# A change to a kernel

A Trainium2 kernel in Tile. Each change is traced through the code before it is run; then its result is given, and at the end why.

## The inputs

From the reference program:

~~~python
D_MODEL = 2048
BATCH = 1
SEQ = 256
DEPTH = 1
N_MIXERS = 4
MEM_LEN = 256
RMS_EPS = 1e-6
NEG = -1e30
BIG = 1e30
SSD_EXPAND = 2
SSD_D_INNER = SSD_EXPAND * D_MODEL
SSD_HEAD_DIM = 64
SSD_N_HEADS = SSD_D_INNER // SSD_HEAD_DIM
SSD_N_GROUPS = 8
SSD_HPG = SSD_N_HEADS // SSD_N_GROUPS
SSD_D_STATE = 128
SSD_CONV = 4
SSD_CHUNK = 128
SSD_CONV_DIM = SSD_D_INNER + 2 * SSD_N_GROUPS * SSD_D_STATE
SSD_IN_DIM = SSD_D_INNER + SSD_CONV_DIM + SSD_N_HEADS
NSA_HEAD_DIM = 128
NSA_N_HEADS = D_MODEL // NSA_HEAD_DIM
NSA_KV_GROUPS = 4
NSA_HPG = NSA_N_HEADS // NSA_KV_GROUPS
NSA_KV_DIM = NSA_KV_GROUPS * NSA_HEAD_DIM
NSA_CMP_BLOCK = 32
NSA_CMP_STRIDE = 16
NSA_CMP_HIDDEN = 256
NSA_SLC_BLOCK = 64
NSA_TOPK = 16
NSA_N_LOCAL = 2
NSA_WINDOW = 512
NSA_Q_BLOCK = 64
NSA_WIN_Q_BLOCK = 128
NSA_IN_DIM = NSA_N_HEADS * NSA_HEAD_DIM + 6 * NSA_KV_DIM + 3 * NSA_N_HEADS
SGU_CHUNK = 128
SGU_WIDTH = 2 * D_MODEL
SGU_GROUPS = 8
SGU_GROUP_DIM = SGU_WIDTH // SGU_GROUPS
XA_HEADS = 4
~~~

The reference program's inputs, by name, type and shape:

~~~text
x: float32 [1, 256, 2048]
mem: float32 [1, 256, 2048]
norm_pre: float32 [1, 3, 2048]
norm_post: float32 [1, 3, 2048]
norm_mem: float32 [1, 2048]
ssd_w_in: float32 [1, 2048, 10304]
ssd_conv_w: float32 [1, 4, 6144]
ssd_conv_b: float32 [1, 6144]
ssd_dt_bias: float32 [1, 64]
ssd_a_log: float32 [1, 64]
ssd_d: float32 [1, 64]
ssd_norm_g: float32 [1, 4096]
ssd_w_out: float32 [1, 4096, 2048]
nsa_w_in: float32 [0, 2048, 5168]
nsa_cmp_pos: float32 [0, 2, 32, 128]
nsa_cmp_w1: float32 [0, 2, 4096, 256]
nsa_cmp_w2: float32 [0, 2, 256, 128]
nsa_w_out: float32 [0, 2048, 2048]
sgu_w_in: float32 [0, 2048, 8192]
sgu_b_in: float32 [0, 8192]
sgu_ln_g: float32 [0, 4096]
sgu_w_spatial: float32 [0, 8, 128, 128]
sgu_b_spatial: float32 [0, 8, 128]
sgu_w_out: float32 [0, 4096, 2048]
pool_w_in: float32 [0, 2048, 2048]
pool_w_group: float32 [0, 4, 512, 512]
pool_scale: float32 [0, 4, 512]
pool_w_out: float32 [0, 2048, 2048]
xa_w_q: float32 [1, 2048, 512]
xa_w_kv: float32 [1, 2048, 1024]
xa_w_o: float32 [1, 512, 2048]
ffn_w_up: float32 [1, 2048, 11264]
ffn_conv_w: float32 [1, 3, 11264]
ffn_conv_b: float32 [1, 11264]
ffn_w_down: float32 [1, 5632, 2048]
~~~

## The kernel

This version passes the check below.

~~~python
from contextlib import ExitStack, nullcontext
import concourse.bass as bass
import concourse.tile as tile
from concourse import mybir
from concourse._compat import with_exitstack
F32 = mybir.dt.float32
FR = mybir.dt.float32r
I32 = mybir.dt.int32
AF = mybir.ActivationFunctionType
OP = mybir.AluOpType
T = 256
DM = 2048
KD = DM // 128
DI = 4096
NH = 64
NG = 8
NP = DI // 128
XH = 4
FH = 5632
NF = FH // 128
EPS = 1e-6
SETS = ((0, 15), (15, 30), (30, 44))
GS = 16
PV = {}
_o = 0
for _n, _w in (("pre", 3 * KD), ("post", 3 * KD), ("gmem", KD), ("cw", 48 * 4), ("cb", 48), ("ng", NP),
               ("dsk", NP), ("fw", 2 * NF * 3), ("fb", 2 * NF), ("dtb", 1)):
    PV[_n] = _o
    _o += _w
PVN = _o
RAW_BUFS, SPLIT_BUFS = 3, 4
class Slot:
    def __init__(self):
        self.lanes, self.pe, self.early, self.late, self.tail, self.opener = [], {}, [], [], [], None
@with_exitstack
def hybrid_layer_kernel(ctx, tc, xT, memT, pvd, alog, w_dt, w_in, w_kv, w_q, w_out, w_o, w_up, w_dn, out):
    nc = tc.nc
    V, S, P, PE = nc.vector, nc.scalar, nc.gpsimd, nc.tensor
    consts = ctx.enter_context(tc.tile_pool(name="consts", bufs=1))
    rawp = ctx.enter_context(tc.tile_pool(name="raw", bufs=RAW_BUFS))
    splitp = ctx.enter_context(tc.tile_pool(name="split", bufs=SPLIT_BUFS))
    psum = ctx.enter_context(tc.tile_pool(name="psum", bufs=1, space=bass.MemoryType.PSUM))
    dram = ctx.enter_context(tc.tile_pool(name="dram", bufs=1, space=bass.MemoryType.DRAM))
    pv = consts.tile([128, PVN], F32, name="pv")
    H = consts.tile([128, KD, 2 * T], FR, name="H")
    G = consts.tile([128, GS, 2 * T], FR, name="G")
    m = consts.tile([128, KD, T], F32, name="m")
    jp = consts.tile([128, 128], I32, name="jp")
    ident = consts.tile([128, 128], F32, name="ident")
    tri = consts.tile([128, 128], F32, name="tri")
    after = consts.tile([128, 128], F32, name="after")
    fold = consts.tile([128, 64], F32, name="fold")
    ones = consts.tile([128, 1], F32, name="ones")
    mhalf = consts.tile([128, 2], F32, name="mhalf")
    ry = consts.tile([128, 2], F32, name="ry")
    def col(name, j):
        return pv[:, PV[name] + j:PV[name] + j + 1]
    chunks, hi_t, lo_t, raw_t = [], {}, {}, {}
    state = {"dma": 0, "hi": 0, "lo": 0, "limit": 0}
    def issue_dma(c):
        src, n = chunks[c][:2]
        raw_t[c] = rawp.tile([128, 2048], F32, name="raw")
        nc.sync.dma_start(raw_t[c][:, :n], src)
    def dma_upto(c):
        while state["dma"] < min(c, len(chunks)):
            issue_dma(state["dma"])
            state["dma"] += 1
    def span(c, h):
        return h * 1024, min(chunks[c][1], (h + 1) * 1024)
    def split_hi(c, h):
        kind = chunks[c][2]
        if kind == "dt":
            if h == 0:
                hi = splitp.tile([128, 1024], FR, name="hi")
                lo = splitp.tile([128, 1024], FR, name="lo")
                hi_t[c, 0], lo_t[c, 0] = hi, lo
                r = raw_t[c][:, :1024].rearrange("p (k n) -> p k n", n=64)
                for t, q in ((hi, 0), (lo, 8)):
                    S.activation(t.rearrange("p (k a n) -> p k a n", a=2, n=64)[:, :, 0], r[:, q:q + 8], AF.Copy)
            return
        a, b = span(c, h)
        hi_t[c, h] = splitp.tile([128, 1024], FR, name="hi")
        S.activation(hi_t[c, h][:, :b - a], raw_t[c][:, a:b], AF.Copy)
    def split_lo(c, h):
        kind = chunks[c][2]
        if kind == "dt":
            if h == 0:
                r = raw_t[c][:, :1024].rearrange("p (k n) -> p k n", n=64)
                for t, q in ((hi_t[c, 0], 0), (lo_t[c, 0], 8)):
                    t4 = t.rearrange("p (k a n) -> p k a n", a=2, n=64)
                    V.tensor_tensor(t4[:, :, 1], r[:, q:q + 8], t4[:, :, 0].bitcast(F32), op=OP.subtract)
            return
        a, b = span(c, h)
        lo_t[c, h] = splitp.tile([128, 1024], FR, name="lo")
        V.tensor_tensor(lo_t[c, h][:, :b - a], raw_t[c][:, a:b], hi_t[c, h][:, :b - a].bitcast(F32),
                        op=OP.subtract)
    def hi_upto(e):
        while state["hi"] < min(e, 2 * len(chunks)):
            c, h = divmod(state["hi"], 2)
            dma_upto(c + 1)
            split_hi(c, h)
            state["hi"] += 1
    def split_upto(e):
        while state["lo"] < min(e, 2 * len(chunks)):
            c, h = divmod(state["lo"], 2)
            hi_upto(state["lo"] + 1)
            split_lo(c, h)
            state["lo"] += 1
            if h == 1:
                dma_upto(c + 1 + RAW_BUFS)
    def fill():
        if state["lo"] < state["hi"]:
            split_upto(state["lo"] + 1)
        hi_upto(min(state["hi"] + 1, state["limit"]))
        step()
    bg = []
    def step(n=1):
        while bg and n:
            if next(bg[0], bg) is bg:
                bg.pop(0)
            else:
                n -= 1
    def run(fn, *args):
        g = fn(*args)
        if hasattr(g, "__next__"):
            for _ in g:
                fill()
    def w_part(c, k, which):
        h, k = divmod(k, 8)
        return (hi_t if which == 0 else lo_t)[c, h][:, k * 128:(k + 1) * 128]
    slots = []
    def new_chunk(src, n, kind="w"):
        chunks.append((src, n, kind))
        return len(chunks) - 1
    def slot():
        slots.append(Slot())
        return len(slots) - 1
    hooked = {}
    def sl(i):
        return hooked.setdefault(i, Slot())
    def add_block(src, n, mov, post, lane_of=None):
        s = slot() if lane_of is None else lane_of
        c = new_chunk(src, n)
        slots[s].lanes.append((c, 0, mov, post, None))
        return s
    def mm3(ps, whi, wlo, xhi, xlo, start, stop):
        PE.matmul(ps, whi, xhi, start=start, stop=False)
        PE.matmul(ps, whi, xlo, start=False, stop=False)
        PE.matmul(ps, wlo, xhi, start=False, stop=stop)
    def hilo(dst, src, scale=None):
        hi, lo = dst
        if scale is None:
            S.activation(hi, src, AF.Copy)
            yield
            V.tensor_tensor(lo, src, hi.bitcast(F32), op=OP.subtract)
        else:
            S.activation(hi, src, AF.Copy, scale=scale)
            yield
            V.scalar_tensor_tensor(lo, src, scale, hi.bitcast(F32), op0=OP.mult, op1=OP.subtract)
    def now(g):
        for _ in g:
            pass
    def halves(t):
        return t[:, 0:T], t[:, T:2 * T]
    class Norm:
        def __init__(self, pool, dim, prior=None, keep=None, name="rb"):
            self.pool, self.dim, self.prior, self.keep, self.name, self.n = pool, dim, prior, keep, name, 0
        def add(self, sq, eng=None, last=False):
            if self.n == 0:
                self.accs = [sq]
            elif last:
                self.accs.append(sq)
            else:
                (eng or V).tensor_tensor(self.accs[0], self.accs[0], sq, op=OP.add)
            self.n += 1
        def split(self):
            self.accs = [self.accs[0][:, 0], self.accs[0][:, 1]]
        def pe1(self):
            ps = psum.tile([128, 512], F32, name="ms", bufs=2)
            for t in range(2):
                for i, a in enumerate(self.accs):
                    PE.matmul(ps[:, t:t + 1], a[:, t * 128:(t + 1) * 128], ones, start=(i == 0),
                              stop=(i == len(self.accs) - 1))
            v = self.pool.tile([128, 2], F32, name="nv", bufs=2)
            r = self.keep if self.keep is not None else self.pool.tile([128, 2], F32, name="nr", bufs=2)
            if self.prior is None:
                V.tensor_scalar(v, ps[:, 0:2], 1.0 / self.dim, EPS, op0=OP.mult, op1=OP.add)
            else:
                q = self.prior
                V.scalar_tensor_tensor(v, ps[:, 0:2], 1.0 / self.dim, q, op0=OP.mult, op1=OP.mult)
                V.tensor_tensor(v, v, q, op=OP.mult)
                V.tensor_scalar(v, v, EPS, None, op0=OP.add)
            P.tensor_tensor(r, v, mhalf, op=OP.pow)
            if self.prior is not None:
                P.tensor_tensor(r, r, self.prior, op=OP.mult)
            self.r = r
        def pe2(self, copy=True):
            ps = psum.tile([128, 512], F32, name="ms", bufs=2)
            for t in range(2):
                PE.transpose(ps[:, t * 128:(t + 1) * 128], self.r[:, t:t + 1].to_broadcast([128, 128]), ident)
            self.wide = ps[:, :T]
            if copy:
                self.rbc = self.pool.tile([128, T], F32, name=self.name, bufs=1 if self.name != "rb" else 2)
                V.tensor_copy(self.rbc, ps[:, :T])
    nc.scalar.dma_start(pv, pvd)
    P.iota(jp, pattern=[[1, 128]], base=0, channel_multiplier=-1)
    V.memset(ones, 1.0)
    V.memset(mhalf, -0.5)
    def make_consts():
        V.tensor_scalar(ident, jp, 0.0, None, op0=OP.is_equal)
        V.tensor_scalar(tri, jp, 0.0, None, op0=OP.is_ge)
        V.tensor_scalar(after, jp, 0.0, None, op0=OP.is_lt)
        V.tensor_tensor(fold, ident[:, 0:64], ident[:, 64:128], op=OP.add)
    phA = ExitStack()
    wA = phA.enter_context(tc.tile_pool(name="wA", bufs=1))
    B = {}
    movG = [G[:, k] for k in range(GS)]
    movH = [H[:, k] for k in range(KD)]
    x_norm = Norm(wA, DM, name="rx")
    def load_t(dst, src, j):
        nc.sync.dma_start(dst[:, 4 * j:4 * j + 4], src[:, 4 * j:4 * j + 4])
    def pair(k, t=None):
        return (m if t is None else t)[:, 2 * k:2 * k + 2]
    def x_sq(j):
        sq = wA.tile([128, 2, T], F32, name="rows" if j else "xacc", bufs=4 if j else 1)
        S.activation(sq, pair(j), AF.Square)
        x_norm.add(sq)
    def x_scaled(ps):
        t = wA.tile([128, T], F32, name="ev", bufs=2)
        V.tensor_tensor(t, ps[:, :T], x_norm.rbc, op=OP.mult)
        return t
    def behind(x):
        return tc.issue_after(x.ins) if x is not None else nullcontext()
    def x_h(j):
        def fn():
            for k in range(2 * j, 2 * j + 2):
                now(hilo(halves(H[:, k]), m[:, k], col("pre", k)))
        return fn
    def wide(rbc):
        return rbc[:, None, :].to_broadcast([128, 2, T])
    dtt = wA.tile([128, 2, NH], F32, name="dtt", bufs=1)
    acs = wA.tile([128, 2, NH], F32, name="acs", bufs=1)
    nrem = wA.tile([128, NH], F32, name="rem", bufs=1)
    nega = wA.tile([128, NH], F32, name="nega", bufs=1)
    rows_d = dram.tile([NH, T], F32, name="rows_d")
    def dt_mm(c):
        def fn(ps, k):
            w = (hi_t if k < 8 else lo_t)[c, 0][:, (k % 8) * 128:(k % 8 + 1) * 128]
            PE.matmul(ps[:, :T], w, H[:, k, 0:T], start=(k == 0), stop=False)
            PE.matmul(ps[:, :T], w, H[:, k, T:], start=False, stop=(k == KD - 1))
        return fn
    def dt_post(ps):
        t = wA.tile([128, T], F32, name="u", bufs=3)
        S.activation(t, x_scaled(ps), AF.Identity, bias=col("dtb", 0))
        B["dtT"] = t
    def dt2():
        ps = psum.tile([128, 512], F32, name="ms", bufs=2)
        for t in range(2):
            PE.matmul(ps[:, t * NH:(t + 1) * NH], B["dtT"][:, t * 128:(t + 1) * 128], fold, start=True, stop=True)
        n = 2 * NH
        w = wA.tile([128, 768], F32, name="dtw", bufs=1)
        x, a, e, z, z2, p = (w[:, i * n:(i + 1) * n] for i in range(6))
        S.activation(x, ps[:, :n], AF.Copy)
        S.activation(nega, nega, AF.Exp)
        yield
        V.scalar_tensor_tensor(a, x, -1.0, x, op0=OP.mult, op1=OP.min)
        S.activation(e, a, AF.Exp)
        yield
        V.tensor_scalar(a, e, 2.0, None, op0=OP.add)
        V.reciprocal(p, a)
        yield
        V.tensor_tensor(z, e, p, op=OP.mult)
        V.tensor_tensor(z2, z, z, op=OP.mult)
        yield
        V.tensor_scalar(p, z2, 2.0 / 15, None, op0=OP.mult)
        for i in (13, 11, 9, 7, 5, 3):
            V.scalar_tensor_tensor(p, p, 2.0 / i, z2, op0=OP.add, op1=OP.mult)
        V.scalar_tensor_tensor(p, p, 2.0, z, op0=OP.add, op1=OP.mult)
        yield
        dt = dtt.rearrange("p a b -> p (a b)")
        V.scalar_tensor_tensor(dt, x, 0.0, p, op0=OP.max, op1=OP.add)
        B["a"] = a
        for t in range(2):
            V.scalar_tensor_tensor(a[:, t * NH:(t + 1) * NH], dtt[:, t], -1.0, nega, op0=OP.mult, op1=OP.mult)
    def dt3():
        a = B["a"]
        ps = psum.tile([128, 512], F32, name="ms", bufs=2)
        for t in range(2):
            PE.matmul(ps[:, t * NH:(t + 1) * NH], tri, a[:, t * NH:(t + 1) * NH], start=True, stop=True)
        PE.matmul(ps[:, 2 * NH:3 * NH], after, a[:, :NH], start=True, stop=True)
        V.tensor_copy(acs.rearrange("p a b -> p (a b)"), ps[:, :2 * NH])
        S.activation(nrem, ps[:, 2 * NH:3 * NH], AF.Copy, scale=-1.0)
    def dt4():
        ps = psum.tile([128, 512], F32, name="ms", bufs=2)
        for t in range(2):
            PE.transpose(ps[0:64, t * 128:(t + 1) * 128], acs[:, t], ident)
        r = wA.tile([64, T], F32, name="rowt", bufs=1)
        S.activation(r, ps[0:64, :T], AF.Copy)
        nc.sync.dma_start(rows_d, r)
    ssd_norm = Norm(wA, DI, keep=ry)
    def conv(ps, blk, dst):
        u = wA.tile([128, T], F32, name="u", bufs=3)
        ps = x_scaled(ps)
        w = PV["cw"] + 4 * blk
        S.activation(u, ps[:, :T], AF.Identity, bias=col("cb", blk), scale=pv[:, w + 3:w + 4])
        yield
        for j in (2, 1, 0):
            d = 3 - j
            V.scalar_tensor_tensor(u[:, d:], ps[:, :T - d], pv[:, w + j:w + j + 1], u[:, d:],
                                   op0=OP.mult, op1=OP.add)
        S.activation(dst, u, AF.Silu)
    def bc_post(which, blk):
        def post(ps):
            t = wA.tile([128, T], F32, name="xsT", bufs=2)
            yield from conv(ps, blk, t)
            yield
            d = wA.tile([128, 2 * T], FR, name=which, bufs=1)
            yield from hilo(halves(d), t)
            B[which] = d
        return post
    def cb_mm(g):
        def fn():
            ps = psum.tile([128, 512], F32, name="ms", bufs=2)
            b, c = B["BT"], B["CT"]
            for st, (o, l0) in enumerate(((0, 0), (256, 128))):
                bh, bl = b[:, st * 128:(st + 1) * 128], b[:, T + st * 128:T + (st + 1) * 128]
                mm3(ps[:, o:o + T - l0], bh, bl, c[:, l0:T], c[:, T + l0:], True, True)
            cb = wA.tile([128, 3, 2, 128], F32, name="cbm", bufs=2)
            p3 = ps[:, :384].rearrange("p (a b) -> p a b", b=128)
            for h in range(2):
                V.tensor_tensor(cb[:, 0:3:2, h], p3[:, 0:3:2], tri[:, None, :].to_broadcast([128, 2, 128]), op=OP.mult)
                S.activation(cb[:, 1, h], p3[:, 1], AF.Copy)
            B["cb", g] = cb
        return fn
    def load_rows(i):
        def fn():
            r = wA.tile([128, 2, T], F32, name="rows", bufs=4)
            src = rows_d[2 * i:2 * i + 2]
            nc.sync.dma_start(r, bass.AP(tensor=src.tensor, offset=src.offset, ap=[[0, 128], [T, 2], [1, T]]))
            B["rows", i] = r
        return fn
    dec = wA.tile([128, 4, 768], F32, name="dec", bufs=1)
    def decay(i):
        def fn():
            r = B.pop(("rows", i))
            d4 = dec[:, i % 4].rearrange("p (a h l) -> p a h l", a=3, h=2)
            for h in range(2):
                j = 2 * i + h
                S.activation(d4[:, 0, h], r[:, h, 0:128], AF.Relu, bias=acs[:, 0, j:j + 1], scale=-1.0)
                S.activation(d4[:, 1, h], r[:, h, 128:], AF.Relu, bias=nrem[:, j:j + 1], scale=-1.0)
                S.activation(d4[:, 2, h], r[:, h, 128:], AF.Relu, bias=acs[:, 1, j:j + 1], scale=-1.0)
                yield
        return fn
    def decay_exp():
        S.activation(dec, dec, AF.Exp, scale=-1.0)
    def mk_m(i):
        def fn():
            d = dec[:, i % 4]
            cb = B["cb", i // 4].rearrange("p a h l -> p (a h l)")
            V.tensor_tensor(d, d, cb, op=OP.mult)
            mh = wA.tile([128, 768], FR, name="Mh", bufs=1)
            ml = wA.tile([128, 768], FR, name="Ml", bufs=1)
            yield from hilo((mh, ml), d)
            B["M", i] = (mh, ml)
        return fn
    def xs_post(i):
        def post(ps):
            t = wA.tile([128, T], F32, name="xsT", bufs=2)
            yield from conv(ps, i, t)
            B["xsT", i] = t
        return post
    def xs_tr(i):
        def fn():
            t = B["xsT", i]
            ps = psum.tile([128, 512], F32, name="pt", bufs=1)
            for j in range(2):
                PE.transpose(ps[:, j * 128:(j + 1) * 128], t[:, j * 128:(j + 1) * 128], ident)
            B["pt", i] = ps
        return fn
    def xdt(i):
        def fn():
            ps = B.pop(("pt", i))
            f = wA.tile([128, T], F32, name="xd", bufs=1)
            V.tensor_tensor(f.rearrange("p (a h c) -> p a h c", a=2, h=2),
                            ps[:, :T].rearrange("p (a h c) -> p a h c", a=2, h=2),
                            dtt[:, :, 2 * i:2 * i + 2, None].to_broadcast([128, 2, 2, 64]), op=OP.mult)
            d = wA.tile([128, 2 * T], FR, name="xdr", bufs=1)
            yield from hilo(halves(d), f)
            B["xd", i] = d
        return fn
    def y_mm(i):
        def fn():
            mh, ml = B.pop(("M", i))
            d = B.pop(("xd", i))
            ps = psum.tile([128, 512], F32, name="py", bufs=1)
            mm3(ps[:, :], d[:, 0:128], d[:, 256:384], mh[:, 0:512], ml[:, 0:512], True, False)
            mm3(ps[:, 256:512], d[:, 128:256], d[:, 384:512], mh[:, 512:768], ml[:, 512:768], False, True)
            B["y", i] = ps
        return fn
    def z_post(i):
        def post(ps):
            t = wA.tile([128, T], F32, name="sz", bufs=2)
            S.activation(t, x_scaled(ps), AF.Silu)
            B["sz", i] = t
        return post
    def y_post(i):
        def fn():
            y = B.pop(("y", i)).rearrange("p (a h l) -> p a h l", a=2, h=2)
            x = B.pop(("xsT", i)).rearrange("p (a l) -> p a l", a=2)
            sz = B.pop(("sz", i))
            t = wA.tile([128, T], F32, name="yt", bufs=1)
            t3 = t.rearrange("p (a l) -> p a l", a=2)
            for h in range(2):
                q = slice(64 * h, 64 * h + 64)
                V.scalar_tensor_tensor(t3[q], x[q], pv[q, PV["dsk"] + i:PV["dsk"] + i + 1], y[q, :, h],
                                       op0=OP.mult, op1=OP.add)
            V.tensor_tensor(t, t, sz, op=OP.mult)
            yield from hilo(halves(G[:, i % GS]), t, col("ng", i))
            sq = wA.tile([128, T], F32, name="sqy", bufs=2)
            S.activation(sq, t, AF.Square)
            yield
            ssd_norm.add(sq)
        return fn
    def hook(s, kind, fn, k=None):
        x = sl(s)
        if kind == "pe":
            x.pe.setdefault(k, []).append(fn)
        else:
            getattr(x, kind).append(fn)
    order = []
    for g in range(NG):
        order += [("C", g), ("B", g)]
        if g == 0:
            order.append(("dt", 0))
        if g == NG // 2:
            order += [("wo", j) for j in range(KD)]
        for i in range(4 * g, 4 * g + 4):
            order += [("x", i), ("z", i)]
    order += [("wo2", j) for j in range(KD)]
    def wout_post(half, j):
        def post(ps):
            if half == 0:
                S.activation(m[:, j], ps[:, :T], AF.Copy)
                return
            V.tensor_tensor(m[:, j], ps[:, :T], m[:, j], op=OP.add)
            for jj in (() if j < 2 else (0, 1, 2) if j == 2 else (j,)):
                sq = B["wB"].tile([128, T], F32, name="sqB" if jj else "accB", bufs=2 if jj else 1)
                S.activation(sq, m[:, jj], AF.Square)
                S.activation(m[:, jj], m[:, jj], AF.Copy, scale=col("post", jj))
                yield
                B["n1"].add(sq, last=jj == KD - 1)
        return post
    pos = {}
    for kind, i in order:
        pos[kind, i] = 0 if kind in ("B", "dt") and i == 0 else slot()
    def lane(s, src, n, mov, post):
        c = new_chunk(src, n)
        slots[s].lanes.append((c, 0, mov, post, None))
    blk_no = 0
    for kind, i in order:
        s = pos[kind, i]
        if kind in ("C", "B"):
            blk = 32 + (8 if kind == "C" else 0) + i
            lane(s, w_in[blk_no], 2048, movH, bc_post(kind + "T", blk))
            blk_no += 1
            if kind == "B":
                hook(s + 2, "pe", cb_mm(i), 2)
        elif kind == "dt":
            c_dt = new_chunk(w_dt, 1024, "dt")
            slots[s].lanes.append((c_dt, 0, movH, dt_post, dt_mm(c_dt)))
            hook(s + 1, "pe", dt2, 8)
            hook(s + 2, "pe", dt3, 4)
            hook(s + 2, "pe", dt4, 11)
        elif kind == "x":
            lane(s, w_in[blk_no], 2048, movH, xs_post(i))
            blk_no += 1
            d = 2 if i < 2 else 0
            if i == 0:
                for q in range(4):
                    hook(s + 2, "early", load_rows(q))
                    hook(s + 3, "early", decay(q))
                hook(s + 3, "early", decay_exp)
            elif i % 4 == 0:
                for q in range(4):
                    hook(max(3, s - 9 + 2 * q), "early", load_rows(i + q))
                    hook(s - 7 + 2 * q, "late", decay(i + q))
                hook(s - 1, "late", decay_exp)
            if i < 2:
                hook(s + 2, "pe", xs_tr(i), 4 if i == 0 else 12)
                hook(s + 2, "late", xdt(i))
                hook(s + 3 if i == 0 else s + 2, "late", mk_m(i))
                hook(s + 4 if i == 0 else s + 3, "pe", y_mm(i), 6 if i == 0 else 10)
                hook(s + 4 if i == 0 else s + 3, "late", y_post(i))
            elif i < NP - 1:
                hook(s + 2, "early", mk_m(i))
                hook(s + 2, "pe", xs_tr(i), 4)
                hook(s + 2, "late", xdt(i))
                hook(s + 3, "pe", y_mm(i), 6)
                hook(s + 3, "late", y_post(i))
            else:
                hook(s + 1, "pe", xs_tr(i), 14)
                hook(s + 1, "late", mk_m(i))
                hook(s + 1, "late", xdt(i))
                hook(s + 2, "pe", y_mm(i), 6)
                hook(s + 2, "pe", y_post(i), 7)
        elif kind == "z":
            lane(s, w_in[blk_no], 2048, movH, z_post(i))
            blk_no += 1
        else:
            half = 0 if kind == "wo" else 1
            lane(s, w_out[half * KD + i], 2048, movG, wout_post(half, i))
    w2_0 = pos["wo2", 0]
    def open_b():
        phA.close()
        wB = B["wB"] = ctx.enter_context(tc.tile_pool(name="wB", bufs=1))
        B["x"] = wB.tile([128, KD, T], F32, name="x", bufs=1)
        B["n1"] = Norm(wB, DM, prior=ry)
        B["nm"] = Norm(wB, DM, name="rmem")
        B["K"] = B["o"] = wB.tile([128, XH, 2 * T], FR, name="KT", bufs=1)
        B["V"] = wB.tile([128, XH, 2, 2, 128], FR, name="Vt", bufs=1)
        for j in range(4):
            load_t(B["x"], memT, j)
        bg.append(mem_job())
    def mem_job():
        wB = B["wB"]
        for j in range(KD // 2):
            x = pair(j, B["x"])
            for k in range(2):
                yield from hilo(halves(H[:, 2 * j + k]), x[:, k], col("gmem", 2 * j + k))
            sq = wB.tile([128, 2, T], F32, name="sq2" if j else "acc2", bufs=2 if j else 1)
            S.activation(sq, x, AF.Square)
            yield
            B["nm"].add(sq)
            if j % 2:
                load_t(B["x"], xT, j // 2)
        B["nm"].split()
    open_slot = w2_0 + 2
    hook(open_slot, "pe", ssd_norm.pe1, 0)
    sl(open_slot).opener = open_b
    hook(w2_0 + KD - 1, "late", lambda: step(10 ** 6))
    def res_pair(j, rbc, gpre, dst):
        x = pair(j, B["x"])
        with behind(B.get(("lo", gpre, j - 2))):
            V.tensor_tensor(pair(j), pair(j), wide(rbc), op=OP.mult)
        V.tensor_tensor(x, x, pair(j), op=OP.add)
        for k in range(2 * j, 2 * j + 2):
            hi, lo = halves(dst[:, k])
            g = col("pre", gpre * KD + k)
            S.activation(hi, B["x"][:, k], AF.Copy, scale=g)
            B["lo", gpre, j] = V.scalar_tensor_tensor(lo, B["x"][:, k], g, hi.bitcast(F32), op0=OP.mult,
                                                      op1=OP.subtract)
    def res_norm():
        n = Norm(B["wB"], DM)
        for j in range(KD // 2):
            sq = B["wB"].tile([128, 2, T], F32, name="acc2" if j == 0 else "sq2", bufs=2 if j else 1)
            S.activation(sq, pair(j, B["x"]), AF.Square)
            n.add(sq)
        n.split()
        return n
    def v_post(h):
        def post(ps):
            wB = B["wB"]
            t = wB.tile([128, T], F32, name="ev", bufs=2)
            V.tensor_tensor(t, ps[:, :T], B["nm"].rbc, op=OP.mult)
            B["vT", h] = t
        return post
    def k_post(h):
        def post(ps):
            t = B["wB"].tile([128, T], F32, name="ev", bufs=2)
            V.tensor_tensor(t, ps[:, :T], B["nm"].rbc, op=OP.mult)
            yield from hilo(halves(B["K"][:, h]), t)
        return post
    def v_tr(h):
        def fn():
            t = B.pop(("vT", h))
            ps = psum.tile([128, 512], F32, name="pt", bufs=1)
            for j in range(2):
                PE.transpose(ps[:, j * 128:(j + 1) * 128], t[:, j * 128:(j + 1) * 128], ident)
            p3 = ps[:, :T].rearrange("p (a b) -> p a b", b=128)
            yield from hilo((B["V"][:, h, 0], B["V"][:, h, 1]), p3)
        return fn
    def q_post(h):
        def post(ps):
            wB = B["wB"]
            t = wB.tile([128, T], F32, name="ev", bufs=2)
            V.tensor_tensor(t, ps[:, :T], B["n2"].rbc, op=OP.mult)
            q = wB.tile([128, 2 * T], FR, name="q", bufs=1)
            yield from hilo(halves(q), t)
            B["q", h] = q
        return post
    SC = 128 ** -0.5
    def s_mm(h):
        def fn():
            q = B.pop(("q", h))
            ps = psum.tile([128, 512], F32, name="py", bufs=1)
            for t in range(2):
                mm3(ps[:, t * T:(t + 1) * T], q[:, t * 128:(t + 1) * 128], q[:, T + t * 128:T + (t + 1) * 128],
                    B["K"][:, h, 0:T], B["K"][:, h, T:], True, True)
            B["s", h] = ps
        return fn
    def smax(h):
        def fn():
            wB = B["wB"]
            s3 = B.pop(("s", h)).rearrange("p (t k) -> p t k", t=2)
            mx = wB.tile([128, 2], F32, name="mx", bufs=2)
            sm = wB.tile([128, 2], F32, name="sm", bufs=2)
            yield
            V.tensor_reduce(mx, s3, axis=mybir.AxisListType.X, op=OP.max)
            V.tensor_scalar(mx, mx, -SC, None, op0=OP.mult)
            p = wB.tile([128, 2, T], F32, name="p", bufs=1)
            for t in range(2):
                S.activation(p[:, t], s3[:, t], AF.Exp, bias=mx[:, t:t + 1], scale=SC, accum_out=sm[:, t:t + 1])
            yield
            V.reciprocal(sm, sm)
            for t in range(2):
                V.tensor_scalar(p[:, t], p[:, t], sm[:, t:t + 1], None, op0=OP.mult)
            B["p", h] = p
        return fn
    def p_tr(h):
        def fn():
            p = B.pop(("p", h))
            wB = B["wB"]
            ps = psum.tile([128, 512], F32, name="ms", bufs=2)
            for mt in range(2):
                for t in range(2):
                    PE.transpose(ps[:, mt * T + t * 128:mt * T + (t + 1) * 128], p[:, t, mt * 128:(mt + 1) * 128],
                                 ident)
            pt = wB.tile([128, 2, 2 * T], FR, name="pT", bufs=1)
            yield from hilo((pt[:, 0], pt[:, 1]), ps)
            B["pT", h] = pt
        return fn
    def o_mm(h):
        def fn():
            pt = B.pop(("pT", h))
            v = B["V"]
            ps = psum.tile([128, 512], F32, name="pt", bufs=1)
            for mt in range(2):
                mm3(ps[:, :T], v[:, h, 0, mt], v[:, h, 1, mt], pt[:, 0, mt * T:(mt + 1) * T],
                    pt[:, 1, mt * T:(mt + 1) * T], mt == 0, mt == 1)
            B["op", h] = ps
        return fn
    def o_post(h):
        def fn():
            yield from hilo(halves(B["o"][:, h]), B.pop(("op", h))[:, :T])
        return fn
    at = {}
    for kind, h in (("k", 0), ("k", 1), ("k", 2), ("k", 3), ("v", 0), ("v", 1), ("q", 0), ("q", 1), ("q", 2), ("v", 2),
                    ("q", 3), ("v", 3)):
        if kind == "k":
            at[kind, h] = add_block(w_kv[h], 2048, movH, k_post(h))
        elif kind == "v":
            at[kind, h] = add_block(w_kv[XH + h], 2048, movH, v_post(h))
        else:
            at[kind, h] = add_block(w_q[h], 2048, movG, q_post(h))
    s_k0, s_q0, s_wo = at["k", 0], at["q", 0], at["v", 3] + 1
    hook(s_k0, "pe", lambda: B["nm"].pe1(), 2)
    hook(s_k0, "pe", lambda: B["n1"].pe1(), 6)
    hook(s_k0, "pe", lambda: B["nm"].pe2(), 7)
    hook(s_k0, "pe", lambda: B["n1"].pe2(), 12)
    def res1():
        for j in range(KD // 2):
            res_pair(j, B["n1"].rbc, 1, G)
        B["n2"] = res_norm()
    hook(s_k0, "late", res1)
    hook(s_q0, "pe", lambda: B["n2"].pe1(), 12)
    hook(s_q0, "pe", lambda: B["n2"].pe2(), 16)
    for h in range(XH):
        s = at["q", h]
        hook(s + 1, "pe", s_mm(h), 6)
        hook(s + 1, "late", smax(h))
        if h < XH - 1:
            hook(s + 2, "pe", p_tr(h), 8)
            hook(s + 3, "pe", o_mm(h), 4)
            hook(s + 3, "pe", o_post(h), 5)
        else:
            hook(s + 1, "tail", p_tr(h))
    for h in range(XH):
        hook(at["v", h] + 1, "pe", v_tr(h), 2)
    hook(s_wo, "pe", o_mm(XH - 1), 6)
    hook(s_wo, "pe", o_post(XH - 1), 7)
    def wo_post(j):
        def post(ps):
            wB = B["wB"]
            sq = wB.tile([128, T], F32, name="accB" if j == 0 else "sqB", bufs=2 if j else 1)
            if j == 0:
                B["n3"] = Norm(wB, DM)
            S.activation(sq, ps[:, :T], AF.Square)
            S.activation(m[:, j], ps[:, :T], AF.Copy, scale=col("post", KD + j))
            yield
            B["n3"].add(sq, last=j == KD - 1)
        return post
    class MovO:
        def __getitem__(self, k):
            return B["o"][:, k]
        def __len__(self):
            return XH
    for j in range(KD):
        if j % 4 == 0:
            c = new_chunk(w_o[j // 4], 2048)
        s = s_wo if 0 < j < 4 else slot()
        slots[s].lanes.append((c, 4 * (j % 4), MovO(), wo_post(j), None))
    def fconv(ps, blk, dst_name, silu):
        wB = B["wB"]
        t = wB.tile([128, T], F32, name="ev", bufs=2)
        V.tensor_tensor(t, ps[:, :T], B["n4"].rbc, op=OP.mult)
        u = wB.tile([128, T], F32, name="fu", bufs=2)
        w = PV["fw"] + 3 * blk
        S.activation(u, t, AF.Identity, bias=col("fb", blk), scale=pv[:, w + 2:w + 3])
        yield
        for j in (1, 0):
            d = 2 - j
            V.scalar_tensor_tensor(u[:, d:], t[:, :T - d], pv[:, w + j:w + j + 1], u[:, d:],
                                   op0=OP.mult, op1=OP.add)
        if silu:
            s = wB.tile([128, T], F32, name="sg", bufs=2)
            S.activation(s, u, AF.Silu)
            return s
        return u
    def gate_post(f):
        def post(ps):
            B["gate", f] = yield from fconv(ps, f, "sg", True)
        return post
    def val_post(f):
        def post(ps):
            u = yield from fconv(ps, NF + f, "uv", False)
            V.tensor_tensor(u, u, B.pop(("gate", f)), op=OP.mult)
            yield from hilo(halves(G[:, f % GS]), u)
        return post
    def dn_post(si, j):
        def post(ps):
            wB = B["wB"]
            if si == 0:
                S.activation(m[:, j], ps[:, :T], AF.Copy)
                return
            V.tensor_tensor(m[:, j], ps[:, :T], m[:, j], op=OP.add)
            if si == len(SETS) - 1:
                if j == 0:
                    B["n5"] = Norm(wB, DM)
                sq = wB.tile([128, T], F32, name="accB" if j == 0 else "sqB", bufs=2 if j else 1)
                S.activation(sq, m[:, j], AF.Square)
                S.activation(m[:, j], m[:, j], AF.Copy, scale=col("post", 2 * KD + j))
                yield
                B["n5"].add(sq, last=j == KD - 1)
        return post
    up_no = 0
    first_up = len(slots)
    def add_up(f):
        nonlocal up_no
        if f == 0:
            B["late"] = []
            s = add_block(w_up[up_no], 2048, movH, lambda ps: B["late"].append((gate_post(f), ps)))
            add_block(w_up[up_no + 1], 2048, movH, lambda ps: B["late"].append((val_post(f), ps)), lane_of=s)
        else:
            add_block(w_up[up_no], 2048, movH, gate_post(f))
            add_block(w_up[up_no + 1], 2048, movH, val_post(f))
        up_no += 2
    done = 0
    dn_no = 0
    for si, (f0, f1) in enumerate(SETS):
        while done < min(f1 + 1, NF):
            add_up(done)
            done += 1
        for j in range(KD):
            add_block(w_dn[si][j], (f1 - f0) * 128, [G[:, f % GS] for f in range(f0, f1)], dn_post(si, j))
    def chain3():
        B["n3"].pe1()
        B["n3"].pe2()
        for j in range(KD // 2):
            res_pair(j, B["n3"].rbc, 2, H)
        B["n4"] = res_norm()
    hook(first_up, "pe", chain3, 0)
    hook(first_up + 1, "pe", lambda: B["n4"].pe1(), 0)
    hook(first_up + 1, "pe", lambda: B["n4"].pe2(), 0)
    hook(first_up + 1, "pe", lambda: [run(p, ps) for p, ps in B["late"]][:0], 0)
    for c in (0, 1):
        raw_t[c] = rawp.tile([128, 2048], F32, name="raw")
        for h in range(2):
            hi_t[c, h] = splitp.tile([128, 1024], FR, name="hi")
            lo_t[c, h] = splitp.tile([128, 1024], FR, name="lo")
    raw_t[2] = rawp.tile([128, 2048], F32, name="raw")
    for j in range(4):
        load_t(m, xT, j)
        for c in (0, 1, 2):
            q = chunks[c][1] // 4
            nc.sync.dma_start(raw_t[c][:, q * j:q * (j + 1)], chunks[c][0][:, q * j:q * (j + 1)])
    nc.scalar.dma_start(nega, bass.AP(tensor=alog.tensor, offset=alog.offset, ap=[[0, 128], [1, NH]]))
    state.update(dma=3, hi=4, lo=4)
    make_consts()
    def w_first(j):
        for c in (0, 1):
            q = slice(512 * (j % 2), 512 * (j % 2) + 512)
            now(hilo((hi_t[c, j // 2][:, q], lo_t[c, j // 2][:, q]), raw_t[c][:, 512 * j:512 * (j + 1)]))
    for j in range(KD // 2):
        if j % 2 == 0:
            hook(0, "pe", lambda j=j: w_first(j // 2), 6 * j)
        hook(0, "pe", x_h(j), 6 * j)
        hook(0, "tail", lambda j=j: x_sq(j))
    hook(0, "tail", x_norm.split)
    hook(0, "tail", x_norm.pe1)
    hook(0, "tail", x_norm.pe2)
    prev = []
    for i, s in enumerate(slots):
        hk = sl(i)
        need = max(ln[0] for ln in s.lanes) + 1
        state["limit"] = 2 * min(ln[0] for ln in s.lanes) + SPLIT_BUFS
        if hk.opener:
            for ln, ps in prev:
                run(ln[3], ps)
            prev = []
            for fn in hk.pe.pop(0, []):
                run(fn)
            hk.opener()
        split_upto(max(2 * need, state["limit"]))
        for ln, ps in prev:
            if ln[3]:
                run(ln[3], ps)
        for fn in hk.early:
            run(fn)
        lanes = s.lanes
        nk = max([len(ln[2]) for ln in lanes], default=0)
        cnt = 0
        pss = [psum.tile([128, 512], F32, name="pj", bufs=4) for _ in lanes]
        hooks = dict(hk.pe)
        for k in range(nk):
            for ln, ps in zip(lanes, pss):
                for kk in sorted(hooks):
                    if kk <= cnt:
                        for fn in hooks.pop(kk):
                            run(fn)
                c, off, mov = ln[0], ln[1], ln[2]
                cnt += 1
                if ln[4]:
                    ln[4](ps, k)
                    continue
                x = mov[k]
                n = len(mov)
                mm3(ps[:, :T], w_part(c, off + k, 0), w_part(c, off + k, 1), x[:, 0:T], x[:, T:2 * T],
                    k == 0, k == n - 1)
        for kk in sorted(hooks):
            for fn in hooks[kk]:
                run(fn)
        prev = list(zip(lanes, pss))
        for fn in hk.late + hk.tail:
            run(fn)
    for ln, ps in prev:
        run(ln[3], ps)
    n5, wB = B["n5"], B["wB"]
    n5.pe1()
    n5.pe2(copy=False)
    for j in range(KD // 2):
        V.tensor_tensor(pair(j), pair(j), wide(n5.wide), op=OP.mult)
        V.tensor_tensor(pair(j), pair(j, B["x"]), pair(j), op=OP.add)
        nc.sync.dma_start(pair(j, out), pair(j))
def _layout(inp):
    import numpy as np
    a = {k: np.asarray(v) for k, v in inp.items()}
    def blocks(w, cols):
        k, n = w.shape
        return np.ascontiguousarray(w.reshape(k // 128, 128, n // cols, cols).transpose(2, 1, 0, 3))
    def vec(v):
        return np.asarray(v).reshape(-1, 128).T
    f = {}
    for n, v in (("xT", a["x"]), ("memT", a["mem"])):
        f[n] = np.ascontiguousarray(v[0].T.reshape(KD, 128, T).transpose(1, 0, 2))
    cw = a["ssd_conv_w"][0]
    fw = a["ffn_conv_w"][0]
    dtb = np.zeros((128, 1), np.float32)
    dtb[:NH, 0] = a["ssd_dt_bias"][0]
    f["pvd"] = np.ascontiguousarray(np.concatenate([
        vec(a["norm_pre"][0]), vec(a["norm_post"][0]), vec(a["norm_mem"][0]),
        cw.reshape(4, 48, 128).transpose(2, 1, 0).reshape(128, -1), vec(a["ssd_conv_b"][0]),
        vec(a["ssd_norm_g"][0]), vec(np.repeat(a["ssd_d"][0], 64)),
        fw.reshape(3, 2 * NF, 128).transpose(2, 1, 0).reshape(128, -1), vec(a["ffn_conv_b"][0]), dtb], axis=1))
    f["alog"] = np.ascontiguousarray(a["ssd_a_log"][0].reshape(1, NH))
    wi = a["ssd_w_in"][0]
    f["w_dt"] = blocks(wi[:, DI + 6144:], 64).reshape(128, -1)
    wb = blocks(wi[:, :DI + 6144], 128)
    order = []
    for g in range(NG):
        order += [64 + 8 + g, 64 + g]
        for i in range(4 * g, 4 * g + 4):
            order += [32 + i, i]
    f["w_in"] = wb[order].reshape(80, 128, 2048)
    f["w_kv"] = blocks(a["xa_w_kv"][0], 128).reshape(8, 128, 2048)
    f["w_q"] = blocks(a["xa_w_q"][0], 128).reshape(4, 128, 2048)
    wo = blocks(a["ssd_w_out"][0], 128).reshape(KD, 128, 2, KD, 128)
    f["w_out"] = np.ascontiguousarray(wo.transpose(2, 0, 1, 3, 4)).reshape(2 * KD, 128, 2048)
    w = blocks(a["xa_w_o"][0], 128).reshape(4, 4, 128, 4, 128)
    f["w_o"] = np.ascontiguousarray(w.transpose(0, 2, 1, 3, 4)).reshape(4, 128, 2048)
    wu = blocks(a["ffn_w_up"][0], 128).reshape(2, NF, 128, 2048)
    f["w_up"] = np.ascontiguousarray(wu.transpose(1, 0, 2, 3)).reshape(2 * NF, 128, 2048)
    wd = blocks(a["ffn_w_down"][0], 128)
    for i, (f0, f1) in enumerate(SETS):
        f[f"w_dn{i}"] = np.ascontiguousarray(wd[:, :, f0:f1]).reshape(KD, 128, (f1 - f0) * 128)
    return f
_INS = ["xT", "memT", "pvd", "alog", "w_dt", "w_in", "w_kv", "w_q", "w_out", "w_o", "w_up", "w_dn0", "w_dn1", "w_dn2"]
def kernel(**inputs):
    import numpy as _np
    import concourse.bacc as _bacc
    import concourse.tile as _tile
    from concourse import mybir as _mybir
    from concourse.bass_utils import run_bass_kernel_spmd as _run
    nc = _bacc.Bacc("TRN2", target_bir_lowering=False, num_devices=1)
    f = _layout(inputs)
    arrays, args = {}, {}
    for name in _INS:
        a = f[name]
        arrays[f"in_{name}_dram"] = a
        args[name] = nc.dram_tensor(f"in_{name}_dram", a.shape, _mybir.dt.from_np(a.dtype), kind="ExternalInput").ap()
    o = nc.dram_tensor("out_dram", (128, KD, T), _mybir.dt.float32, kind="ExternalOutput").ap()
    dn = [args.pop(f"w_dn{i}") for i in range(len(SETS))]
    with _tile.TileContext(nc, schedule_with_timeline_sim=True) as tc:
        hybrid_layer_kernel(tc, *[args[n] for n in _INS if n in args], dn, o)
    r = _run(nc, [arrays], core_ids=[0])
    got = r.results[0]["out_dram"]
    return _np.ascontiguousarray(got.transpose(2, 1, 0)).reshape(1, T, DM)
~~~

## The check

Each version is built for the chip and then run in the instruction-level simulator with its race detector on. The run must end, and the outputs must be finite and agree with the reference within bounds. A version can fail by a data race, a semaphore race, a deadlock, NaN or inf, wrong values, a read of memory that it has not written, or a refusal by the build. The simulator fills memory that was never written with NaN and refuses most reads of bytes that still belong to an earlier tile. Tile gives a tile its slot at its first write; tiles of one tag take their slots in the order in which the code first writes them, while other ready work may be reordered; a deadlock over slots is found when the kernel is built. The race detector takes semaphore waits and drains, with what follows from them, as order. Queue order serves between TensorE's matmuls and transposes, except in the row-tile case below; on another engine it does not order a compute instruction's write after an earlier compute instruction's read, whatever the distance. It also counts as data races, when nothing orders them, two engines on one PSUM bank and 32-partition quadrant, reads included; two matmuls from different row tiles of one tiling mode into one bank and quadrant; and two Pool instructions in which different Q7 cores both read or both write the same 16 partitions, the cores being counted from each operand's start partition. A wait on an engine's compute instruction covers its earlier compute instructions. Most reads of SBUF or PSUM bytes last written under another tensor's name are refused, padding included.

## Change 1, to the kernel above

~~~diff
--- before.py
+++ after.py
@@ -202,7 +202,7 @@
             if copy:
                 self.rbc = self.pool.tile([128, T], F32, name=self.name, bufs=1 if self.name != "rb" else 2)
                 V.tensor_copy(self.rbc, ps[:, :T])
-    nc.scalar.dma_start(pv, pvd)
+    nc.scalar.dma_start(pv[:, :PV["cw"]], pvd[:, :PV["cw"]])
     P.iota(jp, pattern=[[1, 128]], base=0, channel_multiplier=-1)
     V.memset(ones, 1.0)
     V.memset(mhalf, -0.5)
@@ -452,7 +452,7 @@
         return post
     pos = {}
     for kind, i in order:
-        pos[kind, i] = 0 if kind in ("B", "dt") and i == 0 else slot()
+        pos[kind, i] = 0 if kind == "B" and i == 0 else slot()
     def lane(s, src, n, mov, post):
         c = new_chunk(src, n)
         slots[s].lanes.append((c, 0, mov, post, None))
@@ -482,7 +482,7 @@
                 hook(s + 3, "early", decay_exp)
             elif i % 4 == 0:
                 for q in range(4):
-                    hook(max(3, s - 9 + 2 * q), "early", load_rows(i + q))
+                    hook(max(4, s - 9 + 2 * q), "early", load_rows(i + q))
                     hook(s - 7 + 2 * q, "late", decay(i + q))
                 hook(s - 1, "late", decay_exp)
             if i < 2:
@@ -772,18 +772,19 @@
     hook(first_up + 1, "pe", lambda: B["n4"].pe1(), 0)
     hook(first_up + 1, "pe", lambda: B["n4"].pe2(), 0)
     hook(first_up + 1, "pe", lambda: [run(p, ps) for p, ps in B["late"]][:0], 0)
-    for c in (0, 1):
+    for c in (0, 1, 2):
         raw_t[c] = rawp.tile([128, 2048], F32, name="raw")
-        for h in range(2):
+    for h in range(2):
+        for c in (0, 1):
             hi_t[c, h] = splitp.tile([128, 1024], FR, name="hi")
             lo_t[c, h] = splitp.tile([128, 1024], FR, name="lo")
-    raw_t[2] = rawp.tile([128, 2048], F32, name="raw")
     for j in range(4):
         load_t(m, xT, j)
-        for c in (0, 1, 2):
-            q = chunks[c][1] // 4
-            nc.sync.dma_start(raw_t[c][:, q * j:q * (j + 1)], chunks[c][0][:, q * j:q * (j + 1)])
-    nc.scalar.dma_start(nega, bass.AP(tensor=alog.tensor, offset=alog.offset, ap=[[0, 128], [1, NH]]))
+        for c in (0, 1):
+            nc.sync.dma_start(raw_t[c][:, 512 * j:512 * (j + 1)], chunks[c][0][:, 512 * j:512 * (j + 1)])
+    nc.sync.dma_start(raw_t[2][:, :1024], chunks[2][0])
+    nc.sync.dma_start(pv[:, PV["cw"]:], pvd[:, PV["cw"]:])
+    nc.sync.dma_start(nega, bass.AP(tensor=alog.tensor, offset=alog.offset, ap=[[0, 128], [1, NH]]))
     state.update(dma=3, hi=4, lo=4)
     make_consts()
     def w_first(j):
@@ -792,8 +793,8 @@
             now(hilo((hi_t[c, j // 2][:, q], lo_t[c, j // 2][:, q]), raw_t[c][:, 512 * j:512 * (j + 1)]))
     for j in range(KD // 2):
         if j % 2 == 0:
-            hook(0, "pe", lambda j=j: w_first(j // 2), 6 * j)
-        hook(0, "pe", x_h(j), 6 * j)
+            hook(0, "pe", lambda j=j: w_first(j // 2), 4 * j)
+        hook(0, "pe", x_h(j), 4 * j)
         hook(0, "tail", lambda j=j: x_sq(j))
     hook(0, "tail", x_norm.split)
     hook(0, "tail", x_norm.pe1)
~~~

### Trace

1. Hunks in order.
 - The `pv` load is cut. The scalar queue brings columns below `PV["cw"]`, and a later sync DMA brings the rest.
 - `("dt", 0)` leaves slot 0 and gets its own slot, so all later slots move by one.
 - The floor for `load_rows(i + q)` goes from 3 to 4.
 - The three `raw` tiles are created first. The `hi`/`lo` tiles are created in h-outer order.
 - Chunks 0 and 1 still load in quarters, chunk 2 loads in one DMA after them, and `nega` moves to sync.
 - Slot 0 "pe" hooks move from `6 * j` to `4 * j`.

2. Are all `pv` bytes written before use? `PV["cw"]` = 48+48+16 = 112. The first DMA covers 0..111, holding `pre`, `post` and `gmem`. The second covers 112..PVN-1. Slot 0 reads only `col("pre", k)` with k at most 15. The first reads of `cw` and `cb` are in `conv`, at the start of slot 1, and `dtb` is read in slot 2. The sync DMA is written in the code before the slot loop, so it comes first, and its completion is a tracked dependency on that tile. The two regions are disjoint and their union is the whole tile.

3. New slot map. C0 calls `slot()` and gets 0, B0 takes the literal 0, and dt gets 1. Then x0=2, z0=3, x1=4, z1=5, x2=6, z2=7, x3=8, z3=9, C1=10, B1=11, x4=12. Chunks are still created in the order C0=0, B0=1, dt=2, x0=3, so `chunks[2][0]` is `w_dt`. `blocks(..., 64)` gives (1,128,16,64), reshaped to [128,1024], which matches `raw_t[2][:, :1024]`.

4. Do the slot 0 hooks stay ahead of the matmuls? There are now two lanes, so `cnt` is 2k when lane 0 reaches k. `x_h(j)` writes `H` blocks 2j and 2j+1 and fires at 4j, which is k=2j, before the matmul. First trip: at cnt 0, `w_first(0)` then `x_h(0)`. Middle: j=4 gives cnt 16, k=8; `w_first(2)` writes `hi_t[c, 1]` columns 0..511, which is what `w_part` reads for k=8..11. Last: j=7 gives cnt 28, k=14. j=6 at cnt 24 runs `w_first(3)` for k=12..15. Every operand is produced by code before its matmul.

5. Do the splits for dt still happen? In slot 0, need=2 and limit=4 with lo=hi=4, so `split_upto(4)` does nothing. The hooks there return None, so no `fill()` runs. In slot 1, need=3 and limit=2*2+4=8. `split_upto(8)` does (2,0), writing dt `hi` and `lo`, then (2,1), which is empty but calls `dma_upto(6)`. It then does (3,0) and (3,1), and `dma_upto(7)`. `dt_mm` reads only `hi_t[2,0]` and `lo_t[2,0]`, 1024 columns each; both stride-128 halves were written by `split_hi` and `split_lo`.

6. Can the tags `hi`, `lo` or `raw` stall for ever? First writes of `hi`: (0,0), (1,0), (0,1), (1,1) fill the four slots. dt, (3,0) and (3,1) then take slots freed by slot 0 matmuls, all written earlier in the code. Slot 2 has limit 10, so (4,0) takes the fourth and (4,1) takes dt's slot, whose readers are slot 1's matmuls. `raw`: chunks 0, 1, 2 use three buffers. Chunk 3 waits for `w_first` reads of chunk 0, and chunk 5 waits for dt's split, which the code places before `dma_upto(6)`. No tile waits on a later reader.

7. Does the dt chain keep its order? Slot 1 start runs the two `bc_post`. Slot 2 start runs `dt_post`, which needs `x_norm.rbc` from slot 0's tail. Slot 2 cnt 2 is `cb_mm(0)`, with both `B["BT"]` and `B["CT"]` set. At cnt 8 comes `dt2`, where `B["dtT"]` exists. `dt3` and `dt4` are in slot 3 at 4 and 11. Tag `u` has three buffers: C0, B0, dt, then x0 at slot 3 reuses C0's. `dtT` is last read in slot 2, so it holds no one up. Tag `ms` users each read their bank before the next but one is opened.

8. Could a row load precede `rows_d`? `load_rows(0..3)` is at s+2 = 4, early. For i=4, s-9+2q = 3, 5, 7, 9 becomes 4, 5, 7, 9 under the new floor. `dt4` writes `rows_d` in slot 3, so even the earliest follows it. With floor 3 the load would have come before the write, so the floor change is what settles this.

9. `rows` with four buffers: `load_rows(4)` in slot 4 is the fifth row load and waits for `decay(0)`, slot 5 early. Does anything on the way need a sync DMA queued behind it? Slot 4 (chunk 5) has already run `split_upto(14)`, with DMAs issued through chunk 9. In slot 5, chunk 7 is split on data already requested; chunk 10's DMA comes after the blocked load in the code but is needed only in slot 8. `decay(0)` itself needs rows 0, `acs` and `nrem`, all earlier. The chain is finite.

10. `dec` reuse: `mk_m(0)` is late in slot 5, registered before `decay(4)`, which is also late in slot 5. `mk_m(1)` is late 6, `decay(5)` late 7. `mk_m(2)` is early 8, `decay(6)` late 9. `mk_m(3)` is early 10, `decay(7)` and `decay_exp` late 11. Each overwrite follows its reader, and `decay_exp` comes before `mk_m(4)` at early 14.

11. `xdt(0)` is late in slot 4 with `dtt` done in slot 2. Tag `xsT`, two buffers: x2's conv at slot 7 start needs x0's, read last by `y_post(0)` late 6. C1 at slot 11 takes x2's (late 9), and B1 at slot 12 takes x3's (late 11). These hold.

12. `nega` on sync comes after `raw` 2 in the code, and `dt2` takes `Exp` of it in slot 2, a tracked read. Its broadcast source has step 0, which is allowed for a source. PSUM use falls to two `pj` banks in slot 0, then one. Tile sizes do not change. Later hooks (`w2_0 + 2`, `s_k0`, `first_up`) are relative to slot numbers and move together.

13. Weighing: no place found where a read comes before its write, or where a slot waits for later work. The riskiest new access is the row load in slot 4, closed by `max(4, s - 9 + 2 * q)` with `dt4` at slot 3. Next is `H` and weight production at `4 * j`, which equals the two-lane count. The forecast is a pass with values as before.

Verdict before the run: it passes the check (chance of passing: 93 in 100).

### Result

The version passed the check.

## Why change 1 passed

A near version produced NaN or inf:

~~~text
NonfiniteError: rows_d_92 has 65536 nan elements, 100%
~~~

From that version to this one:

~~~diff
--- before.py
+++ after.py
@@ -483,5 +483,5 @@
             elif i % 4 == 0:
                 for q in range(4):
-                    hook(max(3, s - 9 + 2 * q), "early", load_rows(i + q))
+                    hook(max(4, s - 9 + 2 * q), "early", load_rows(i + q))
                     hook(s - 7 + 2 * q, "late", decay(i + q))
                 hook(s - 1, "late", decay_exp)
~~~

The tight place is the ordering around `rows_d`. Giving `("dt", 0)` its own slot moves `dt4` to slot 3, "pe" position 11, while block x4 lands in slot 12. For `i` = 4 and `q` = 0, `s - 9 + 2 * q` is 3, and "early" hooks of a slot run before its "pe" hooks. `max(4, s - 9 + 2 * q)` puts `load_rows(4)` in slot 4, after `nc.sync.dma_start(rows_d, r)` has been written in the code. `load_rows(0)` to `load_rows(3)` sit at `s + 2` = 4 as well.

The near version differs only in `max(3, ...)`. There `load_rows(4)` is issued in slot 3 before `dt4`, so it reads rows 8 and 9 of DRAM that nothing has written. The message names `rows_d`, 100% NaN; its 65536 matches the 128 × 2 × 256 elements of one broadcast load. Tile orders a read after writes already traced; it cannot make an earlier-traced read wait for a later write. The code shows this order, and the check's text gives the NaN fill. In the kernel before the change, floor 3 was safe because dt shared slot 0: `dt4` was then in slot 2.

On a chip. No chip run of this version is shown, and a pass in the simulator leaves that open.

The trace in hindsight. The forecast was right. Step 8 decided it: it placed `dt4` in slot 3, computed 3, 5, 7, 9 for the four loads of x4 to x7, and said that under floor 3 "the load would have come before the write", which the near version's run shows. The recount agrees on slot 12 for x4, on column 112 for the `pv` cut, on limit 8 in slot 1, and on DMAs through chunk 9 by slot 4. The pass also settles, for the build and simulator, the doubts about `hi`, `raw`, `rows` and `dec` reuse in steps 6, 9 and 10.

To carry over. When a producer is moved to a later slot of a software pipeline, recompute the slot of every consumer, including those clamped by a constant such as `max(3, ...)`, and compare hook kinds within a slot, since "early" runs before "pe".
